# A change to a kernel

A Trainium2 kernel in Tile. Each change is traced through the code before it is run; then its result is given, and at the end why.

## The inputs

From the reference program:

~~~python
D_MODEL = 1024
BATCH = 1
SEQ = 512
DEPTH = 1
DEC_BATCH = 8
DEC_SEQ = 4
PAST_LEN = 4096
PAGE_SIZE = 128
HG_HEADS = 4
HG_DK = 128
HG_DV = 128
HG_CHUNK = 64
MLA_HEADS = 4
QK_NOPE = 128
QK_ROPE = 64
V_DIM = 128
Q_LORA = 768
KV_LORA = 256
ROPE_THETA = 10000.0
Q_BLOCK = 128
D_FF = 2816
EPS = 1e-6
HG_KW = HG_HEADS * HG_DK
HG_WIDTH = HG_HEADS * HG_DV
MLA_WIDTH = MLA_HEADS * V_DIM
MIX_WIDTH = HG_WIDTH + MLA_WIDTH
IN_SIZES = (HG_KW, HG_KW, HG_WIDTH, HG_WIDTH, Q_LORA, KV_LORA, QK_ROPE)
IN_WIDTH = sum(IN_SIZES)
IN_OFFSETS = [int(v) for v in np.cumsum(IN_SIZES)[:-1]]
N_NORMS = 6
kernel_name = "hymba_hgrn2_mla_macaron_step"
_drawn_inputs = setup_inputs
def setup_inputs(seed: int = 0) -> dict:
    key = jax.random.key(seed)
    ks = jax.random.split(key, 20)
    n_pages = PAST_LEN // PAGE_SIZE
    n_used = DEC_BATCH * n_pages
    n_pool = (5 * n_used) // 4
    nrm = lambda k, shape, s: jax.random.normal(k, shape, dtype=jnp.float32) * s
    page_table = jax.random.permutation(ks[5], n_pool)[:n_used].reshape(DEC_BATCH, n_pages).astype(jnp.int32)
    return {
        "x_prompt": nrm(ks[0], (BATCH, SEQ, D_MODEL), 1.0),
        "x_sample": nrm(ks[1], (DEC_BATCH, DEC_SEQ, D_MODEL), 1.0),
        "cache_kv_latent": nrm(ks[2], (DEPTH, n_pool, PAGE_SIZE, KV_LORA), 1.0),
        "cache_k_rope": nrm(ks[3], (DEPTH, n_pool, PAGE_SIZE, QK_ROPE), 1.0),
        "state_hgrn": nrm(ks[4], (DEPTH, DEC_BATCH, HG_HEADS, HG_DK, HG_DV), 0.5),
        "page_table": page_table,
        "hgrn_lb_logits": nrm(ks[6], (DEPTH + 1, HG_KW), 0.5),
        "norm_g": 1.0 + nrm(ks[7], (DEPTH, N_NORMS, D_MODEL), 0.1),
        "w_ffn_gate": nrm(ks[8], (DEPTH, 2, D_MODEL, D_FF), D_MODEL ** -0.5),
        "w_ffn_up": nrm(ks[9], (DEPTH, 2, D_MODEL, D_FF), D_MODEL ** -0.5),
        "w_ffn_down": nrm(ks[10], (DEPTH, 2, D_FF, D_MODEL), D_FF ** -0.5),
        "w_in": nrm(ks[11], (DEPTH, D_MODEL, IN_WIDTH), D_MODEL ** -0.5),
        "q_norm_g": 1.0 + nrm(ks[12], (DEPTH, Q_LORA), 0.1),
        "w_q_up": nrm(ks[13], (DEPTH, Q_LORA, MLA_HEADS, QK_NOPE + QK_ROPE), Q_LORA ** -0.5),
        "kv_norm_g": 1.0 + nrm(ks[14], (DEPTH, KV_LORA), 0.1),
        "w_kv_up": nrm(ks[15], (DEPTH, KV_LORA, MLA_HEADS, QK_NOPE + V_DIM), KV_LORA ** -0.5),
        "hg_norm_g": 1.0 + nrm(ks[16], (DEPTH, HG_DV), 0.1),
        "w_out": nrm(ks[17], (DEPTH, MIX_WIDTH, D_MODEL), MIX_WIDTH ** -0.5),
    }
def setup_inputs(seed=0):
    import zlib
    import numpy as np
    out = dict(_drawn_inputs(seed))
    spreads = {}
    factors = {'cache_k_rope': 3.51, 'q_norm_g': 3.498}
    for name, (base, spread) in spreads.items():
        noise = np.random.default_rng([zlib.crc32(name.encode()), seed]).standard_normal(out[name].shape)
        drawn = base * np.exp(spread * noise) if base else spread * noise
        out[name] = __import__('jax').numpy.asarray(drawn.astype(out[name].dtype))
    for name, factor in factors.items():
        out[name] = (out[name] * factor).astype(out[name].dtype)
    return out
~~~

## The kernel

This version passes the check below. Parts that the changes do not touch are left out, as marked.

~~~python
import numpy as np
from contextlib import ExitStack, contextmanager
import concourse.bass as bass
import concourse.tile as tile
from concourse import mybir
from concourse._compat import with_exitstack
F32 = mybir.dt.float32
F32R = mybir.dt.float32r
BF16 = mybir.dt.bfloat16
I32 = mybir.dt.int32
U8 = mybir.dt.uint8
AF = mybir.ActivationFunctionType
ALU = mybir.AluOpType
AX = mybir.AxisListType
P = 128
D = 1024
KD = D // P
TP = 512
NB = 8
NT = 4
TS = NB * NT
T = TP + TS
HS = (256, T - 256)
HM = max(HS)
DFF = 2816
NF = DFF // P
FCH = (((0, 8), (8, 7), (15, 7)), ((0, 6), (6, 6), (12, 5), (17, 5)))
NH = 4
R = 256
RD = 64
QL = 768
KQ = QL // P
PAST = 4096
PAGE = 128
NPG = PAST // PAGE
ROWS = 8
NBLK = PAST * NB // (P * ROWS)
EPS = 1e-6
SCALE = 1.0 / float(np.sqrt(192.0))
NEG = -1e30
STAG = 4
PJ, PJU = ((0, 0, 0, 0), (2, 2, 2, 9)), 0
NPS, PRT = {"ps": 4, "acc": 4, "pr": 1}, "ps"
USQ, PPOOL = (), 2
JOBS = (0, 1, 2, 6, 7, 8, 3, 4, 5)
CQ, NST = (0, 0, 0, 0, 3), 3
FILL = (3, (6,), 8)
PTB, PEB, QNB = 2, 2, 1
QB, DRATE = 1, 0.8
KHB, STB = 2, 1
NAT_D, NAT_N = 8, 8
POOL_D, POOL_M, POOL_N, POOL_E, POOL_F = 4, 4, 4, 0, 4
LEVELS = (64, 32, 16, 8, 4, 2, 1)
C_ID, C_COS, C_SIN, C_RST, C_CAUS, C_NEW, C_VB, C_P8 = np.cumsum([0, 128, T, T, T, 128, TS, NB]).tolist()
C_W = C_P8 + 1
V_QG, V_KVG, V_HGG, V_LB = 48, 54, 56, 57
V_N = 65
def _constants():
    cf = np.zeros((P, C_W), np.float32)
    p = np.arange(P)
    cf[:, C_ID : C_ID + P] = np.eye(P, dtype=np.float32)
    pos = np.concatenate([np.arange(TP), PAST + np.tile(np.arange(NT), NB)]).astype(np.float32)
    half = RD // 2
# ... lines 64 to 67 left out
    t = np.arange(T)
    cf[:, C_RST : C_RST + T] = np.where(t < TP, t % P != 0, t % NT != 0)[None, :]
    cf[:, C_CAUS : C_CAUS + P] = np.where(p[None, :] <= p[:, None], 0.0, NEG)
    qb, qt = p // (NT * NH), (p // NH) % NT
    s = np.arange(TS)
    ok = (s[None, :] // NT == qb[:, None]) & (s[None, :] % NT <= qt[:, None])
    cf[:, C_NEW : C_NEW + TS] = np.where(ok, 0.0, NEG)
    cf[:, C_VB : C_VB + NB] = p[:, None] // NT == np.arange(NB)[None, :]
    cf[:, C_P8] = p % 16
    cm = np.zeros((P, len(LEVELS) + 1, P), np.float32)
    for i, m in enumerate(LEVELS):
        blk = p // (2 * m)
        up = (p // m) % 2
        cm[:, i] = (blk[:, None] == blk[None, :]) & (up[:, None] == 0) & (up[None, :] == 1)
    cm[:, len(LEVELS)] = np.eye(P, dtype=np.float32)
    return cf, cm
@with_exitstack
# ... lines 85 to 89 left out
):
    nc = tc.nc
    sb = ctx.enter_context(tc.tile_pool(name="sb", bufs=1))
    act = ctx.enter_context(tc.tile_pool(name="act", bufs=1))
    pp = ctx.enter_context(tc.tile_pool(name="pp", bufs=1, space=bass.MemoryType.PSUM))
    dr = ctx.enter_context(tc.tile_pool(name="dr", bufs=1, space=bass.MemoryType.DRAM))
    cur = [sb]
    nc.scalar.preload_act_table_set("natural_log_exp_and_others")
    halves = (slice(0, HS[0]), slice(HS[0], T))
    BOTH = (0, 1)
    def mk(shape, dt, tag, bufs=1, pool=None):
        return (pool or cur[-1]).tile(shape, dt, name=tag, tag=tag, bufs=bufs)
    @contextmanager
    def scope(name):
        with tc.tile_pool(name=name, bufs=1, reuse_waits="tile") as p_:
            cur.append(p_)
            yield p_
            cur.pop()
    def ps(name, tag="ps"):
        return pp.tile([P, 512], F32, name=name, tag=tag, bufs=NPS[tag])
    def f32(ap):
        return ap.bitcast(F32)
    def actslot(name, x, dt=F32, shape=None):
        return mk(shape or [P, KD, HS[x]], dt, name + "ab"[x], pool=act)
    ident = mk([P, P], F32, "ident")
    nc.scalar.dma_start(ident, cf[:, C_ID : C_ID + P])
    h = [actslot("h", x) for x in BOTH]
    def hslices(lo, n):
        out = []
        for x in BOTH:
            o = halves[x].start
            a, b = max(lo, o), min(lo + n, halves[x].stop)
            if a < b:
                out.append((x, slice(a - o, b - o), slice(a - lo, b - lo)))
        return out
# ... lines 125 to 184 left out
    def gcol(j):
        return gv[:, j : j + 1]
    def split(hi, lo, src):
        nc.scalar.copy(hi, src)
        nc.vector.tensor_tensor(lo, src, f32(hi), op=ALU.subtract)
    def tmp(tag, n, bufs=2, pool=sb):
        return mk([P, HM], F32, tag, bufs, pool=pool)[:, :n]
    def sumsq_pe(srcs):
        n = srcs[0].shape[-1]
        pr = ps("pr", PRT)
        for k, s in enumerate(srcs):
            q = tmp("sq1", n)
            nc.scalar.activation(q, s, AF.Square)
            nc.tensor.matmul(pr[:, :n], ones, q, start=k == 0, stop=k == len(srcs) - 1)
        return pr[:, :n]
    def sumsq(srcs, eng=None):
        n = srcs[0].shape[-1]
        acc = tmp("ssq", n)
        for k, s in enumerate(srcs):
            if k == 0:
                nc.scalar.activation(acc, s, AF.Square)
            else:
                q = tmp("sq1", n)
                nc.scalar.activation(q, s, AF.Square)
                (eng or nc.vector).tensor_tensor(acc, acc, q, op=ALU.add)
        return allsum(acc)
    def allsum(acc):
        pr = ps("pr", PRT)
        n = acc.shape[-1]
        nc.tensor.matmul(pr[:, :n], ones, acc, start=True, stop=True)
        return pr[:, :n]
    def rstd(out, ss, n, r=None):
        t = tmp("rs_t", out.shape[-1])
        if r is None:
            nc.scalar.activation(t, ss, AF.Ln, scale=1.0 / n, bias=epst)
            nc.scalar.activation(out, t, AF.Exp, scale=-0.5)
        else:
            nc.vector.tensor_tensor(t, r, r, op=ALU.mult)
            nc.vector.scalar_tensor_tensor(t, ss, 1.0 / n, t, op0=ALU.mult, op1=ALU.mult)
            nc.scalar.activation(t, t, AF.Ln, scale=1.0, bias=epst)
            nc.scalar.activation(t, t, AF.Exp, scale=-0.5)
            nc.vector.tensor_tensor(out, t, r, op=ALU.mult)
    def scaled_split(hi, lo, src, g):
        nc.scalar.mul(hi, src, g)
        nc.vector.scalar_tensor_tensor(lo, src, g, f32(hi), op0=ALU.mult, op1=ALU.subtract)
    def make_u(norm, x):
        h_ = actslot("uh", x, F32R)
        l_ = actslot("ul", x, F32R)
        r = tmp("rn" + "ab"[x], HS[x], 1)
        for k in range(KD):
            scaled_split(h_[:, k], l_[:, k], h[x][:, k], gcol(norm * 8 + k))
        rstd(r, (sumsq_pe if norm in USQ else sumsq)([h[x][:, k] for k in range(KD)]), D)
        return h_, l_, r
    wcnt = [0, 0]
    def weight(srcs, kt, bufs=0):
        w = mk([P, 8, P], F32, "wraw", 3, pool=sb)
        if bufs:
            wh = mk([P, 8, P], F32R, "whx", STAG, pool=st)
            wl = mk([P, 8, P], F32R, "wlx", STAG, pool=st)
        else:
            wh = mk([P, 8, P], F32R, "wh", 2, pool=sb)
            wl = mk([P, 8, P], F32R, "wl", 2, pool=sb)
        n = P // len(srcs)
        for i, s in enumerate(srcs):
            nc.sync.dma_start(w[:, :kt, i * n : (i + 1) * n], s)
        wcnt[0] += 1
        nc.scalar.copy(wh[:, :kt], w[:, :kt])
        eng = nc.gpsimd if wcnt[1] and wcnt[0] % POOL_D < wcnt[1] else nc.vector
        eng.tensor_tensor(wl[:, :kt], w[:, :kt], f32(wh[:, :kt]), op=ALU.subtract)
        return wh, wl, kt
    def mm3(out, pairs):
        n = 0
        last = 3 * len(pairs) - 1
        for (ah, al), (bh, bl) in pairs:
            for a, b in ((ah, bh), (ah, bl), (al, bh)):
                nc.tensor.matmul(out, a, b, start=n == 0, stop=n == last)
                n += 1
    def gemm(wt, act_):
        wh, wl, kt = wt
        acc = ps("acc", "acc")
        n = act_[0].shape[-1]
        mm3(acc[:, :n], [((wh[:, k], wl[:, k]), (act_[0][:, k], act_[1][:, k])) for k in range(kt)])
        return acc[:, :n]
    def wcols(w, k0, kt, c0, n=P):
        return w[k0 * P : (k0 + kt) * P, c0 : c0 + n].rearrange("(k p) f -> p k f", p=P)
    def scale_sq(acc, mT, d, g, norm):
        q = acc if d == 0 else tmp("sq1", acc.shape[-1])
        nc.scalar.activation(q, mT[:, d], AF.Square)
        if d:
            nc.vector.tensor_tensor(acc, acc, q, op=ALU.add)
        nc.scalar.mul(mT[:, d], mT[:, d], g[:, norm * 8 + d : norm * 8 + d + 1])
    def post(x, mT, acc, r):
        s = tmp("s_post", HS[x])
        rstd(s, allsum(acc), D, r)
        yield
        for k in range(0, KD, 2):
            ks = slice(k, k + 2)
            eng = nc.gpsimd if KD - k <= PPOOL else nc.vector
            eng.tensor_tensor(mT[:, ks], mT[:, ks], s[:, None, :].broadcast_to([P, 2, HS[x]]), op=ALU.mult)
            eng.tensor_tensor(h[x][:, ks], h[x][:, ks], mT[:, ks], op=ALU.add)
    def sigmoid(out, z):
        nc.scalar.activation(out, z, AF.Exp, scale=-1.0)
        nc.scalar.activation(out, out, AF.Ln, bias=ones[:, :1])
        nc.scalar.activation(out, out, AF.Exp, scale=-1.0)
    def ffn(i, n_pre, n_post, xs, after=None, pre=None):
        pool = cur[-1]
        yield
        u = pre or {x: make_u(n_pre, x) for x in xs}
        r2 = {}
        for x in xs:
            r2[x] = u[x][2]
        yield
        mT = {x: actslot("m", x) for x in xs}
        ends = []
        for c, (f0, nf) in enumerate(FCH[i]):
            hh = {x: mk([P, FCH[i][0][1], HS[x]], F32R, "hh" + "ab"[x], pool=pool) for x in xs}
            hl = {x: mk([P, FCH[i][0][1], HS[x]], F32R, "hl" + "ab"[x], pool=pool) for x in xs}
            for j in range(nf):
                f = f0 + j
                wg_ = weight([wcols(w_g[i], 0, KD, f * P)], KD)
                ga = {x: gemm(wg_, u[x]) for x in xs}
                wu_ = weight([wcols(w_u[i], 0, KD, f * P)], KD)
                up = {x: gemm(wu_, u[x]) for x in xs}
                for x in xs:
                    s = tmp("sil", HS[x], 3, pool)
                    t = tmp("sit", HS[x], 2, pool)
                    nc.vector.tensor_tensor(s, ga[x], r2[x], op=ALU.mult)
                    sigmoid(t, s)
                    nc.vector.tensor_tensor(s, s, t, op=ALU.mult)
                    nc.vector.tensor_tensor(s, s, up[x], op=ALU.mult)
                    split(hh[x][:, j], hl[x][:, j], s)
                yield
            last = c == len(FCH[i]) - 1
            if last:
                sacc = {x: tmp("ssm" + "ab"[x], HS[x], 1, pool) for x in xs}
            groups = [(d,) for d in range(KD)] if not last or len(xs) == 1 else [(d,) for d in range(KD - STAG)] + [tuple(range(KD - STAG, KD))]
            for grp in groups:
                wts = {d: weight([wcols(w_d[i], f0, nf, d * P)], nf, bufs=len(grp) > 1) for d in grp}
                for x in xs:
                    for d in grp:
                        acc = gemm(wts[d], (hh[x], hl[x]))
                        if c == 0:
                            nc.scalar.copy(mT[x][:, d], acc)
                        else:
                            nc.vector.tensor_tensor(mT[x][:, d], mT[x][:, d], acc, op=ALU.add)
                        if last:
                            scale_sq(sacc[x], mT[x], d, gq, n_post)
                    if last and grp is groups[-1]:
                        ends.append((x, post(x, mT[x], sacc[x], u[x][2])))
                        next(ends[-1][1])
                yield
        for x, p in ends:
            next(p, None)
            if after:
                after(x)
    stg = ExitStack()
    st = stg.enter_context(tc.tile_pool(name="st", bufs=1, side="right", reuse_waits="tile"))
    with scope("ffn0"):
        U = [None, None]
        hsp = [dr.tile([P, KD, HS[x]], F32, name="hsp%d" % x, tag="hsp%d" % x) for x in BOTH]
        def pre_mix(x):
            nc.sync.dma_start(hsp[x], h[x])
            U[x] = make_u(2, x)
        for _ in ffn(0, 0, 1, BOTH, pre_mix):
            pass
    wcnt[1] = POOL_M
    oT = [actslot("m", x) for x in BOTH]
    def unspill(x):
        h[x] = mk([P, KD, HS[x]], F32, ("q0", "hb")[x], pool=act)
        nc.sync.dma_start(h[x], hsp[x])
    dK = ctx.enter_context(tc.tile_pool(name="dk", bufs=1))
    qsT = mk([P, 3, NB, NT, NH], F32, "qsT", pool=dK)
    kss = mk([P, 3, TS], F32, "kss", pool=dK)
    cns = mk([TS, R], F32, "cns", pool=dK)
    q2 = qsT.rearrange("p j b t h -> p j (b t h)")
    def project(x):
        unspill(x)
        oh = actslot("uh", x, F32R)
        ol = actslot("ul", x, F32R)
        for k in range(KD):
            split(oh[:, k], ol[:, k], oT[x][:, k])
        yield
        mT = actslot("m", x)
        sacc = tmp("ssp", HS[x], 1, dK)
        for d in range(KD):
            acc = gemm(weight([wcols(w_o, 0, KD, d * P)], KD), (oh, ol))
            nc.scalar.copy(mT[:, d], acc)
            scale_sq(sacc, mT, d, gv, 3)
            yield
        yield from post(x, mT, sacc, None)
    def store(x):
        for i in range(5):
            n = P if i < 4 else TS
            for x_, src, dst in hslices(i * P, n):
                if x_ != x:
                    continue
                m = src.stop - src.start
                yt = mk([P, D], F32, "yt", 2)
                for q in range(2):
                    py = ps("py")
                    for k in range(4):
                        nc.tensor.transpose(py[:m, k * P : (k + 1) * P], h[x][:, 4 * q + k, src], ident)
                    nc.scalar.copy(yt[:m, q * 512 : (q + 1) * 512], py[:m])
                nc.sync.dma_start(y_p[i * P + dst.start : i * P + dst.stop, :] if i < 4 else y_s, yt[:m])
    with scope("mix") as mx_:
        Kh = mk([P, 3, T], F32R, "ha", pool=act)
        zkv = mk([P, 3, T], F32, "hb", pool=act)
        zc, krz = zkv[:, :2], zkv[:, 2]
        trig = mk([P, NH * HS[1]], F32, "trig")[:, : 2 * T].rearrange("p (i t) -> p i t", i=2)
        nc.scalar.dma_start(trig, cf[:, C_COS : C_COS + 2 * T].rearrange("p (i t) -> p i t", i=2))
        cosT, sinT = trig[:, 0], trig[:, 1]
        Cnh = mk([P, 4, R], F32R, "Cnh")
        Cnl = mk([P, 4, R], F32R, "Cnl")
        q0 = mk([P, 2, KQ, HS[0]], F32R, "q0", pool=act)
        q1 = mk([P, 2, KQ, HS[1]], F32R, "q1")
        qh, ql = (q0[:, 0], q1[:, 0]), (q0[:, 1], q1[:, 1])
        s_q = [mk([P, HS[x]], F32, "s_q%d" % x) for x in BOTH]
        def zgemm(srcs):
            w = weight(srcs, KD)
            return [gemm(w, U[x]) for x in BOTH]
        def cq(j, a, x):
            scaled_split(qh[x][:, j], ql[x][:, j], a, gcol(V_QG + j))
            q = tmp("sq1", HS[x])
            nc.scalar.activation(s_q[x] if j == 0 else q, a, AF.Square)
            if j:
                nc.vector.tensor_tensor(s_q[x], s_q[x], q, op=ALU.add)
        def kvz(j, a, x):
            nc.scalar.copy(zkv[:, j, halves[x]], a)
        def job(i):
            if i < KQ:
                return [wcols(w_in, 0, KD, 2048 + i * P)], cq, i
            i -= KQ
            if i < 2:
                return [wcols(w_in, 0, KD, 2816 + i * P)], kvz, i
            return [wcols(w_in, 0, KD, 3072, RD)] * 2, kvz, i
        jobs = iter(JOBS)
        def more(n):
            for i in [i for _, i in zip(range(n), jobs)]:
                srcs, ev, j = job(i)
                for x, a in enumerate(zgemm(srcs)):
                    ev(j, a, x)
        first = [(weight(srcs, KD, True), ev, j) for srcs, ev, j in (job(next(jobs)) for _ in range(NST))]
        for x in BOTH:
            for w, ev, j in first:
                ev(j, gemm(w, U[x]), x)
        stg.close()
        def rope(dst, src):
            sw = mk([P, T], F32, "rp_sw")
            for a in range(4):
                b = a ^ 1
                nc.scalar.copy(sw[32 * a : 32 * a + 32], src[32 * b : 32 * b + 32])
            nc.vector.tensor_tensor(sw, sw, sinT, op=ALU.mult)
            nc.vector.tensor_tensor(dst, src, cosT, op=ALU.mult)
            nc.vector.tensor_tensor(dst, dst, sw, op=ALU.add)
        def hgrn(hd):
            def zcol(z, off):
                a = zgemm([wcols(w_in, 0, KD, off + hd * P)])
                for x, hs in enumerate(halves):
                    nc.vector.tensor_tensor(z[:, hs], a[x], U[x][2], op=ALU.mult)
            q = mk([P, T], F32, "g_q", 2)
# ... lines 445 to 473 left out
            A = mk([P, 4, P], F32, "g_A")
# ... lines 475 to 477 left out
            for l, m in enumerate(LEVELS + (0,)):
                if m:
                    n = (T if m <= 2 else TP) // (2 * m)
                    E = mk([P, T], F32, "g_E", 2)
                    X = mk([P, T], F32, "g_X", 2)
                    def v4(t):
                        return t[:, : n * 2 * m].rearrange("p (n t m) -> p n t m", t=2, m=m)
# ... lines 485 to 524 left out
            S = None
            for c in range(4):
# ... lines 527 to 537 left out
                S = S2
# ... lines 539 to 567 left out
        with scope("at2"):
# ... lines 569 to 575 left out
            Q = [(qh[x], ql[x]) for x in BOTH]
            with scope("kv"):
# ... lines 578 to 600 left out
                for j in range(2):
                    split(uvh[:, j], uvl[:, j], wv[:, j])
                more(9)
                for x in BOTH:
                    rstd(s_q[x], allsum(s_q[x]), QL, U[x][2])
                for g in range(2):
                    w = weight([wq[:, :, 2 * g + i, P:] for i in range(2)], KQ)
                    a = [gemm(w, Q[x]) for x in BOTH]
                    qz = mk([P, T], F32, "qz")
                    for x, hs in enumerate(halves):
                        nc.vector.tensor_tensor(qz[:, hs], a[x], s_q[x], op=ALU.mult)
                    qr = mk([P, T], F32, "qr")
                    rope(qr, qz)
                    split(qrh[:, g], qrl[:, g], qr)
                    for i in range(2):
                        nc.scalar.copy(qsT[0:RD, 2, :, :, 2 * g + i], qr[i * RD : (i + 1) * RD, TP:].rearrange("p (b t) -> p b t", b=NB))
                cna = mk([P, 5, R + RD], F32, "uha", pool=act)
                for i in range(5):
                    n = P if i < 4 else TS
                    po = ps("po")
                    for j, (s, m) in enumerate(((ckT[:, 0], P), (ckT[:, 1], P), (krT[0:RD], RD))):
                        nc.tensor.transpose(po[:n, j * P : j * P + m], s[:, i * P : i * P + n], ident[:m, :m])
                    cn = cna[:, i]
                    nc.scalar.copy(cn[:n], po[:n, : R + RD])
                    if i < 4:
                        split(Cnh[:, i], Cnl[:, i], cn[:, :R])
                    else:
                        nc.vector.tensor_copy(cns, cn[:n, :R])
                    dst = (ckv_p[i * P : (i + 1) * P], kr_p[i * P : (i + 1) * P]) if i < 4 else (ckv_s, kr_s)
                    nc.sync.dma_start(dst[0], cn[:n, :R])
                    nc.sync.dma_start(dst[1], cn[:n, R:])
                for j in range(2):
                    nc.vector.tensor_copy(kss[:, j], ckT[:, j, TP:])
                nc.vector.tensor_copy(kss[0:RD, 2], krT[0:RD, TP:])
            att = ExitStack()
            att.enter_context(scope("at3"))
            qlt = {}
            qnb = mk([P, NH, HS[1]], F32, "trig", pool=mx_)
            def prep(hd):
                w = weight([wq[:, :, hd, :P]], KQ)
                a = [gemm(w, Q[x]) for x in BOTH]
                qn = tmp("qn", HS[0], QNB, cur[-1])
                nc.vector.tensor_tensor(qn, a[0], s_q[0], op=ALU.mult)
                nc.vector.tensor_tensor(qnb[:, hd], a[1], s_q[1], op=ALU.mult)
                absorb(hd, 0, qn)
            def absorb(hd, x, qn):
                n = HS[x]
                qnh = mk([P, HM], F32R, "qnh", QNB)[:, :n]
                qnl = mk([P, HM], F32R, "qnl", QNB)[:, :n]
                split(qnh, qnl, qn)
                if hd % 2 == 0:
                    qlt[x, hd // 2] = actslot(("ul", "uh")[hd // 2], 1, F32R, [P, 2, 2, 2, n])
                qlr = qlt[x, hd // 2][:, hd % 2]
                for j in range(2):
                    a = ps("acc", "acc")
                    js = slice(j * P, (j + 1) * P)
                    mm3(a[:, :n], [((ukh[:, hd, js], ukl[:, hd, js]), (qnh, qnl))])
                    split(qlr[:, 0, j], qlr[:, 1, j], a[:, :n])
                    if x == 1:
                        nc.scalar.copy(qsT[:, j, :, :, hd], a[:, n - TS : n].rearrange("p (b t) -> p b t", b=NB))
            def soft(hd, x):
                qlr = qlt[x, hd // 2][:, hd % 2]
                qlh, qll = qlr[:, 0], qlr[:, 1]
                r0 = (hd % 2) * RD
                q0 = 2 * x
                ss, pes = {}, {}
                for qt in (q0, q0 + 1):
                    qs = slice(qt * P, (qt + 1) * P)
                    ls = slice((qt - q0) * P, (qt - q0 + 1) * P)
                    N = (qt + 1) * P
                    s = ss[qt] = ps("s")
                    n = 0
                    for j in range(3):
                        if j < 2:
                            qq = (qlh[:, j, ls], qll[:, j, ls])
                            kk = (Kh[:, j, :N], Kl[:, j, :N])
                        else:
                            qq = (qrh[r0 : r0 + RD, hd // 2, qs], qrl[r0 : r0 + RD, hd // 2, qs])
                            kk = (Kh[r0 : r0 + RD, 2, :N], Kl[r0 : r0 + RD, 2, :N])
                        for a_, b_ in ((0, 0), (0, 1), (1, 0)):
                            nc.tensor.matmul(s[:, :N], qq[a_], kk[b_], start=n == 0, stop=False, skip_group_check=True)
                            n += 1
                    nc.tensor.matmul(s[:, qt * P : N], idb, causb, start=False, stop=True, skip_group_check=True)
                for qt in (q0, q0 + 1):
                    N = (qt + 1) * P
                    s = ss[qt]
                    mx = mk([P, 1], F32, "mx", 2, pool=sb)
                    nc.vector.tensor_reduce(mx, s[:, :N], axis=AX.X, op=ALU.max)
                    nc.vector.tensor_scalar_mul(mx, mx, -SCALE)
                    pe = pes[qt] = mk([P, TP], F32, "pe", PEB)
                    sm = mk([P, 1], F32, "sm", 2, pool=sb)
                    nc.scalar.activation(pe[:, :N], s[:, :N], AF.Exp, scale=SCALE, bias=mx, accum_out=sm)
                    nc.vector.reciprocal(sm, sm)
                    nc.vector.tensor_scalar_mul(pe[:, :N], pe[:, :N], sm)
                return pes
            def value(hd, x, pes):
                q0 = 2 * x
                PTh = mk([P, 4, 2 * P], F32R, "PTh", PTB)
                PTl = mk([P, 4, 2 * P], F32R, "PTl", PTB)
                for qt in (q0, q0 + 1):
                    tp = ps("tp")
                    for k in range(qt + 1):
                        nc.tensor.transpose(tp[:, k * P : (k + 1) * P], pes[qt][:, k * P : (k + 1) * P], ident)
                    ds = slice((qt - q0) * P, (qt - q0 + 1) * P)
                    split(PTh[:, : qt + 1, ds], PTl[:, : qt + 1, ds], tp.rearrange("p (k t) -> p k t", k=4)[:, : qt + 1])
                olh = mk([P, 2, 2 * P], F32R, "olh")
                oll = mk([P, 2, 2 * P], F32R, "oll")
                for j in range(2):
                    o = ps("o")
                    n = 0
                    js = slice(j * P, (j + 1) * P)
                    for k in range(q0 + 2):
                        lo = P if k == q0 + 1 else 0
                        for a_, b_ in ((Cnh, PTh), (Cnh, PTl), (Cnl, PTh)):
                            nc.tensor.matmul(o[:, lo : 2 * P], a_[:, k, js], b_[:, k, lo:], start=n == 0, stop=n == 3 * q0 + 5, skip_group_check=True)
                            n += 1
                    split(olh[:, j], oll[:, j], o[:, : 2 * P])
                yield
                o = ps("o")
                mm3(o[:, : 2 * P], [((uvh[:, j, hd], uvl[:, j, hd]), (olh[:, j], oll[:, j])) for j in range(2)])
                nc.scalar.copy(oT[x][:, NH + hd, : 2 * P], o[:, : 2 * P])
            pend = []
            def flush():
                for g in pend:
                    next(g, None)
                pend.clear()
            def attend(hd, x, mid=None):
                sv = soft(hd, x)
                if mid:
                    mid()
                flush()
                v = value(hd, x, sv)
                next(v)
                pend.append(v)
            for hd in range(NH):
                prep(hd)
            for hd in range(NH):
                attend(hd, 0, (lambda: absorb(hd - 2, 1, qnb[:, hd - 2])) if hd >= 2 else None)
            flush()
            pj = project(0)
            next(pj)
            def mid(hd):
                if hd < 2:
                    absorb(hd + 2, 1, qnb[:, hd + 2])
                for _ in range(PJ[0][hd]):
                    next(pj, None)
            for hd in range(NH):
                attend(hd, 1, lambda: mid(hd))
                for _ in range(PJ[1][hd]):
                    next(pj, None)
            if PJU:
                u4 = make_u(4, 0)
            flush()
            if not PJU:
                u4 = make_u(4, 0)
            att.close()
    def start(g):
        next(g)
        return g
    ffa = ExitStack()
    ffa.enter_context(scope("ffa"))
    gb = ffn(1, 4, 5, (0,), pre={0: u4})
    next(gb)
    with scope("dec"):
        o3 = mk([P, 3, 2, P], F32, "o3")
        L3 = mk([P, 3, P], F32, "L3")
        m3 = mk([P, 3, P], F32, "m3")
        qbd = [mk([P, 10, P], F32R, "qbd%d" % i) for i in range(QB)]
        for q in qbd:
            nc.gpsimd.memset(f32(q), 0.0)
        qrep = mk([P, 10, P], F32, "qrep")
        cbs = mk([P, 2, 2, 2, R], F32R, "cbs"), mk([P, 2, 2, 2, R], F32R, "hb", pool=act)
        cbuf = [cbs[i % 2][:, i // 2] for i in range(4)]
        def decode_prep():
            for j in range(10):
                for g in range(4):
                    src = q2[(j % 4) * 32 : (j % 4) * 32 + 32, j // 4]
                    if g % 2:
                        nc.scalar.copy(qrep[g * 32 : g * 32 + 32, j], src)
                    else:
                        nc.vector.tensor_copy(qrep[g * 32 : g * 32 + 32, j], src)
        def decode_new():
            s = ps("s")
            for j in range(3):
                kk = P if j < 2 else RD
                nc.tensor.matmul(s[:, :TS], q2[:kk, j], kss[:kk, j], start=j == 0, stop=False)
            nc.tensor.matmul(s[:, :TS], idb, newb, start=False, stop=True)
            mx = mk([P, 1], F32, "mx", 2, pool=sb)
            nc.vector.tensor_reduce(mx, s[:, :TS], axis=AX.X, op=ALU.max)
            mxb = mk([P, 2, P], F32, "mxb")
            nc.vector.tensor_copy(mxb[:, 0], mx.broadcast_to([P, P]))
            mxs = mk([P, 1], F32, "mxs")
            nc.vector.tensor_scalar_mul(mxs, mx, -SCALE)
            pn = mk([P, TS], F32, "pn")
            sm = mk([P, 1], F32, "sm", 2, pool=sb)
            nc.scalar.activation(pn, s[:, :TS], AF.Exp, scale=SCALE, bias=mxs, accum_out=sm)
            nc.vector.tensor_copy(mxb[:, 1], sm.broadcast_to([P, P]))
            b_ = ps("b")
            for i in range(2):
                nc.tensor.matmul(b_[:, i * P : (i + 1) * P], mxb[:, i], ident, start=True, stop=True)
            nc.vector.tensor_copy(m3[:, 2], b_[:, :P])
            nc.vector.tensor_copy(L3[:, 2], b_[:, P : 2 * P])
            tp = ps("tp")
            nc.tensor.transpose(tp[:TS, :P], pn, ident)
            pnT = mk([TS, P], F32, "pnT")
            nc.vector.tensor_copy(pnT, tp[:TS, :P])
            o = ps("o")
            for j in range(2):
                nc.tensor.matmul(o[:, j * P : (j + 1) * P], cns[:, j * P : (j + 1) * P], pnT, start=True, stop=True)
            nc.vector.tensor_copy(o3[:, 2], o.rearrange("p (j q) -> p j q", j=4)[:, :2])
        slots = ("uhb", "ulb", "ha")
        def decode():
            for b in range(NB):
                q = qbd[b % QB]
                bs = slice(b * 16, b * 16 + 16)
                for g in range(4):
                    gs = slice(g * 32, g * 32 + 32)
                    split(q[gs, :, g * 32 : g * 32 + 16], q[gs, :, g * 32 + 16 : g * 32 + 32], qrep[gs, :, bs])
                for i in range(2):
                    s = ps("s")
                    craws = []
                    for g in range(2):
                        blk = 4 * b + 2 * i + g
                        craw = mk([P, ROWS, R], F32, slots[blk % 3], pool=act)
                        craws.append(craw)
                        rraw = mk([P, ROWS, RD], F32, "rraw", 2)
                        off = bass.IndirectOffsetOnAxis(ap=idx[:, blk : blk + 1], axis=0)
                        nc.gpsimd.indirect_dma_start(craw.rearrange("p a r -> p (a r)"), None, pool_c, off)
                        nc.gpsimd.indirect_dma_start(rraw.rearrange("p a r -> p (a r)"), None, pool_r, off)
                        native = (4 * b + 2 * i + g) % NAT_D < NAT_N
                        kh = mk([P, ROWS, 10, 32], F32 if native else F32R, "kh", KHB)
                        if native:
                            nc.vector.transpose(kh[:, :, :8].rearrange("p a j k -> p a (j k)"), craw)
# ... lines 834 to 839 left out
                        for e in range(2):
                            es = slice(4 * e, 4 * e + 4)
                            kr = mk([P, 4, 320], F32, "kr")
                            nc.vector.transpose(kr[:, :, :R], craw[:, es])
                            nc.vector.transpose(kr[:, :, R:], rraw[:, es])
                            kv_ = kr.rearrange("p a (j k) -> p a j k", k=32)
                            split(kh[:, es], kl[:, es], kv_)
                        n = 0
                        for j in range(10):
# ... lines 849 to 865 left out
                    nc.tensor.matmul(pb[:, :16], ones[:16, :], dg, start=True, stop=True)
                    mb = m3[:, i, bs]
                    nc.vector.tensor_copy(mb, pb[:, :16])
                    nc.vector.tensor_tensor(s1, s1, mb[:, None, :].broadcast_to([P, 16, 16]), op=ALU.subtract)
                    nc.scalar.activation(s1, s1, AF.Exp, scale=SCALE)
                    pq = mk([P, 16, 32], F32R, "pq", STB)
                    split(pq[:, :, :16], pq[:, :, 16:], s1)
                    yield
                    o = ps("o")
                    for c in range(16):
                        if c % 2 == 0:
                            ch, cl = (cbuf[(c // 2) % 4][:, i] for i in range(2))
                            split(ch, cl, craws[c // 8][:, c % 8 : c % 8 + 2])
                        last = c == 15
                        nc.tensor.matmul(o[:32, :R], pq[:, c], ch[:, c % 2], start=c == 0, stop=False, skip_group_check=True)
# ... lines 881 to 887 left out
                    for g in range(4):
                        nc.scalar.copy(o3[g * 32 : g * 32 + 32, i, :, bs], ofv[:, :, g])
                        nc.scalar.copy(L3[g * 32 : g * 32 + 32, i, bs], of[:, 8])
                    yield
        def decode_end():
            uvf = actslot("uh", 1, F32, [P, 2, NH, P])
            for j in range(2):
                nc.sync.dma_start(uvf[:, j], w_kv[j * P : (j + 1) * P].rearrange("p (h c) -> p h c", h=NH)[:, :, P:])
            mM = mk([P, P], F32, "mM")
            nc.vector.tensor_tensor(mM, m3[:, 0], m3[:, 1], op=ALU.max)
# ... lines 898 to 901 left out
            nc.vector.tensor_tensor(mM, L3[:, 0], L3[:, 1], op=ALU.add)
            nc.vector.tensor_tensor(mM, mM, L3[:, 2], op=ALU.add)
            nc.vector.reciprocal(mM, mM)
            nc.vector.tensor_tensor(m3, m3, mM[:, None, :].broadcast_to([P, 3, P]), op=ALU.mult)
            for i in range(3):
                nc.vector.tensor_tensor(o3[:, i], o3[:, i], m3[:, i : i + 1].broadcast_to([P, 2, P]), op=ALU.mult)
            nc.vector.tensor_tensor(o3[:, 0], o3[:, 0], o3[:, 1], op=ALU.add)
            nc.vector.tensor_tensor(o3[:, 0], o3[:, 0], o3[:, 2], op=ALU.add)
            ov = o3[:, 0].rearrange("p j (b t h) -> p j h (b t)", b=NB, t=NT)
            o = ps("o")
            for hd in range(NH):
                for j in range(2):
                    nc.tensor.matmul(o[:, hd * TS : (hd + 1) * TS], uvf[:, j, hd], ov[:, j, hd], start=j == 0, stop=j == 1)
            nc.vector.tensor_copy(oT[1][:, NH:, HS[1] - TS :], o[:, :P].rearrange("p (h t) -> p h t", h=NH))
        wcnt[1] = POOL_N
        decode_prep()
        decode_new()
        ga = decode()
        na, nb = 4 * 16, int((22 + 32) * DRATE)
        ia = ib = 0
        while ia < na:
            if ia * nb <= ib * na:
                next(ga, None)
                ia += 1
            else:
                next(gb, None)
                ib += 1
        for _ in ga:
            pass
        decode_end()
    wcnt[1] = POOL_E
    def tail_a():
        yield from gb
        store(0)
    with scope("fin"):
        gB = ffn(1, 4, 5, (1,))
        next(gB)
        ta = tail_a()
        def fill(n):
            for _ in range(n):
                next(ta, None)
        gp = project(1)
        next(gp)
        fill(FILL[0])
        for d, _ in enumerate(gp):
            fill(d in FILL[1])
        next(gB)
        wcnt[1] = POOL_F
        fill(FILL[2])
        wcnt[1] = POOL_E
        for _ in ta:
            pass
        for _ in gB:
# ... lines 955 to 957 left out
_OUTS = [
    ((TP, D), (1, TP, D)), ((TS, D), (NB, NT, D)),
    ((TP, R), (1, 1, TP, R)), ((TP, RD), (1, 1, TP, RD)), ((NH, P, P), (1, 1, NH, P, P)),
    ((TS, R), (1, NB, NT, R)), ((TS, RD), (1, NB, NT, RD)), ((NB, NH, P, P), (1, NB, NH, P, P)),
]
def _arrays(inputs):
# ... lines 964 to 966 left out
    return {
        "x_p": g["x_prompt"].reshape(TP, D),
        "x_s": g["x_sample"].reshape(TS, D),
        "pool_c": g["cache_kv_latent"].reshape(-1, ROWS * R),
        "pool_r": g["cache_k_rope"].reshape(-1, ROWS * RD),
        "state": g["state_hgrn"].reshape(NB, NH, P, P),
        "ptl": np.ascontiguousarray(np.repeat(g["page_table"].reshape(NBLK, 8), 16, axis=1).T),
        "vecs": np.ascontiguousarray(vecs),
# ... lines 975 to 977 left out
        "w_in": g["w_in"].reshape(D, -1),
        "w_q": g["w_q_up"].reshape(QL, NH * 192),
        "w_kv": g["w_kv_up"].reshape(R, NH * 256),
        "w_o": g["w_out"].reshape(D, D),
        "cf": cf,
        "cm": cm,
    }
def kernel(**inputs):
# ... lines 986 to 990 left out
    args = [nc.dram_tensor(n, a.shape, mybir.dt.from_np(a.dtype), kind="ExternalInput").ap() for n, a in arrays.items()]
    for i, (shape, _) in enumerate(_OUTS):
        args.append(nc.dram_tensor(f"out_{i}", shape, F32, kind="ExternalOutput").ap())
# ... lines 994 to 998 left out
~~~

## The check

Each version is built for the chip and then run in the instruction-level simulator with its race detector on. The run must end, and the outputs must be finite and agree with the reference within bounds. A version can fail by a data race, a semaphore race, a deadlock, NaN or inf, wrong values, a read of memory that it has not written, or a refusal by the build. The simulator fills memory that was never written with NaN and refuses most reads of bytes that still belong to an earlier tile. Tile gives a tile its slot at its first write; tiles of one tag take their slots in the order in which the code first writes them, while other ready work may be reordered; a deadlock over slots is found when the kernel is built.

## Change 1, to the kernel above

~~~diff
--- before.py
+++ after.py
@@ -39,13 +39,15 @@
 SCALE = 1.0 / float(np.sqrt(192.0))
 NEG = -1e30
 STAG = 4
-PJ, PJU = ((0, 0, 0, 0), (2, 2, 2, 9)), 0
+PJ, DORD = (0, 0, 0, 0, 2, 2, 2, 2), "jdjun"
+DP = 6
+PJ0, LOOK = 4, 1
 NPS, PRT = {"ps": 4, "acc": 4, "pr": 1}, "ps"
 USQ, PPOOL = (), 2
 JOBS = (0, 1, 2, 6, 7, 8, 3, 4, 5)
 CQ, NST = (0, 0, 0, 0, 3), 3
 FILL = (3, (6,), 8)
-PTB, PEB, QNB = 2, 2, 1
+PTB, PEB, QNB = 1, 2, 2
 QB, DRATE = 1, 0.8
 KHB, STB = 2, 1
 NAT_D, NAT_N = 8, 8
@@ -289,7 +291,7 @@
     def ffn(i, n_pre, n_post, xs, after=None, pre=None):
         pool = cur[-1]
         yield
-        u = pre or {x: make_u(n_pre, x) for x in xs}
+        u = {x: make_u(n_pre, x) for x in xs} if pre is None else pre
         r2 = {}
         for x in xs:
             r2[x] = u[x][2]
@@ -396,7 +398,7 @@
         Cnh = mk([P, 4, R], F32R, "Cnh")
         Cnl = mk([P, 4, R], F32R, "Cnl")
         q0 = mk([P, 2, KQ, HS[0]], F32R, "q0", pool=act)
-        q1 = mk([P, 2, KQ, HS[1]], F32R, "q1")
+        q1 = mk([P, 2, KQ, HS[1]], F32R, "q1", pool=dK)
         qh, ql = (q0[:, 0], q1[:, 0]), (q0[:, 1], q1[:, 1])
         s_q = [mk([P, HS[x]], F32, "s_q%d" % x) for x in BOTH]
         def zgemm(srcs):
@@ -663,7 +665,9 @@
                 qlh, qll = qlr[:, 0], qlr[:, 1]
                 r0 = (hd % 2) * RD
                 q0 = 2 * x
-                ss, pes = {}, {}
+                ss = {}
+                pe_t = mk([P, 896], F32, "pe", PEB)
+                pes = {q0: pe_t[:, : (q0 + 1) * P], q0 + 1: pe_t[:, (q0 + 1) * P : (2 * q0 + 3) * P]}
                 for qt in (q0, q0 + 1):
                     qs = slice(qt * P, (qt + 1) * P)
                     ls = slice((qt - q0) * P, (qt - q0 + 1) * P)
@@ -687,7 +691,7 @@
                     mx = mk([P, 1], F32, "mx", 2, pool=sb)
                     nc.vector.tensor_reduce(mx, s[:, :N], axis=AX.X, op=ALU.max)
                     nc.vector.tensor_scalar_mul(mx, mx, -SCALE)
-                    pe = pes[qt] = mk([P, TP], F32, "pe", PEB)
+                    pe = pes[qt]
                     sm = mk([P, 1], F32, "sm", 2, pool=sb)
                     nc.scalar.activation(pe[:, :N], s[:, :N], AF.Exp, scale=SCALE, bias=mx, accum_out=sm)
                     nc.vector.reciprocal(sm, sm)
@@ -724,61 +728,63 @@
                 for g in pend:
                     next(g, None)
                 pend.clear()
-            def attend(hd, x, mid=None):
-                sv = soft(hd, x)
-                if mid:
-                    mid()
+            for hd in range(NH):
+                prep(hd)
+            dq = mk([P, 2, KQ * HS[1]], F32R, "q1", pool=dK)
+            qbd = [dq[:, 0, : 10 * P].rearrange("p (j q) -> p j q", j=10)]
+            qrep = f32(dq[:, 1, : 10 * P]).rearrange("p (j q) -> p j q", j=10)
+            nc.gpsimd.memset(f32(qbd[0]), 0.0)
+            def decode_prep():
+                for j in range(10):
+                    for g in range(4):
+                        src = q2[(j % 4) * 32 : (j % 4) * 32 + 32, j // 4]
+                        if g % 2:
+                            nc.scalar.copy(qrep[g * 32 : g * 32 + 32, j], src)
+                        else:
+                            nc.vector.tensor_copy(qrep[g * 32 : g * 32 + 32, j], src)
+            def qsplit(b):
+                q = qbd[b % QB]
+                bs = slice(b * 16, b * 16 + 16)
+                for g in range(4):
+                    gs = slice(g * 32, g * 32 + 32)
+                    split(q[gs, :, g * 32 : g * 32 + 16], q[gs, :, g * 32 + 16 : g * 32 + 32], qrep[gs, :, bs])
+            heads = [(hd, x) for x in BOTH for hd in range(NH)]
+            pe_ = [soft(*heads[i]) for i in range(LOOK)]
+            pj = None
+            for i, (hd, x) in enumerate(heads):
+                if i + LOOK < len(heads):
+                    pe_.append(soft(*heads[i + LOOK]))
+                k = i + LOOK - 2
+                if 0 <= k < NH:
+                    absorb(k, 1, qnb[:, k])
                 flush()
-                v = value(hd, x, sv)
+                if i == PJ0:
+                    pj = project(0)
+                    next(pj)
+                v = value(hd, x, pe_[i])
                 next(v)
                 pend.append(v)
-            for hd in range(NH):
-                prep(hd)
-            for hd in range(NH):
-                attend(hd, 0, (lambda: absorb(hd - 2, 1, qnb[:, hd - 2])) if hd >= 2 else None)
+                if i == DP:
+                    decode_prep()
+                    qsplit(0)
+                for _ in range(PJ[i]):
+                    next(pj, None)
             flush()
-            pj = project(0)
-            next(pj)
-            def mid(hd):
-                if hd < 2:
-                    absorb(hd + 2, 1, qnb[:, hd + 2])
-                for _ in range(PJ[0][hd]):
-                    next(pj, None)
-            for hd in range(NH):
-                attend(hd, 1, lambda: mid(hd))
-                for _ in range(PJ[1][hd]):
-                    next(pj, None)
-            if PJU:
-                u4 = make_u(4, 0)
-            flush()
-            if not PJU:
-                u4 = make_u(4, 0)
             att.close()
     def start(g):
         next(g)
         return g
     ffa = ExitStack()
     ffa.enter_context(scope("ffa"))
-    gb = ffn(1, 4, 5, (0,), pre={0: u4})
+    u4 = {}
+    gb = ffn(1, 4, 5, (0,), pre=u4)
     next(gb)
     with scope("dec"):
         o3 = mk([P, 3, 2, P], F32, "o3")
         L3 = mk([P, 3, P], F32, "L3")
         m3 = mk([P, 3, P], F32, "m3")
-        qbd = [mk([P, 10, P], F32R, "qbd%d" % i) for i in range(QB)]
-        for q in qbd:
-            nc.gpsimd.memset(f32(q), 0.0)
-        qrep = mk([P, 10, P], F32, "qrep")
         cbs = mk([P, 2, 2, 2, R], F32R, "cbs"), mk([P, 2, 2, 2, R], F32R, "hb", pool=act)
         cbuf = [cbs[i % 2][:, i // 2] for i in range(4)]
-        def decode_prep():
-            for j in range(10):
-                for g in range(4):
-                    src = q2[(j % 4) * 32 : (j % 4) * 32 + 32, j // 4]
-                    if g % 2:
-                        nc.scalar.copy(qrep[g * 32 : g * 32 + 32, j], src)
-                    else:
-                        nc.vector.tensor_copy(qrep[g * 32 : g * 32 + 32, j], src)
         def decode_new():
             s = ps("s")
             for j in range(3):
@@ -813,9 +819,8 @@
             for b in range(NB):
                 q = qbd[b % QB]
                 bs = slice(b * 16, b * 16 + 16)
-                for g in range(4):
-                    gs = slice(g * 32, g * 32 + 32)
-                    split(q[gs, :, g * 32 : g * 32 + 16], q[gs, :, g * 32 + 16 : g * 32 + 32], qrep[gs, :, bs])
+                if b:
+                    qsplit(b)
                 for i in range(2):
                     s = ps("s")
                     craws = []
@@ -914,11 +919,18 @@
                     nc.tensor.matmul(o[:, hd * TS : (hd + 1) * TS], uvf[:, j, hd], ov[:, j, hd], start=j == 0, stop=j == 1)
             nc.vector.tensor_copy(oT[1][:, NH:, HS[1] - TS :], o[:, :P].rearrange("p (h t) -> p h t", h=NH))
         wcnt[1] = POOL_N
-        decode_prep()
-        decode_new()
         ga = decode()
+        for d in DORD:
+            if d == "n":
+                decode_new()
+            elif d == "j":
+                next(pj, None)
+            elif d == "u":
+                u4[0] = make_u(4, 0)
+            else:
+                next(ga)
         na, nb = 4 * 16, int((22 + 32) * DRATE)
-        ia = ib = 0
+        ia, ib = DORD.count("d"), 0
         while ia < na:
             if ia * nb <= ib * na:
                 next(ga, None)
~~~

### Trace

1. The hunks, in order.
   - Constants: `PJ` becomes flat and `DORD="jdjun"`, `DP=6`, `PJ0=4`, `LOOK=1` are new. `PTB` goes 2→1 and `QNB` 1→2.
   - `ffn`: `pre or {...}` becomes a test on `None`.
   - `q1` moves from the mix pool to `dK`.
   - `soft`: one `pe_t` [P, 896] per head replaces two [P, 512] tiles.
   - Attention: `attend`/`mid` become a loop with lookahead. `dq` takes tag `q1` and carries `qbd` and `qrep`. `qsplit(0)` moves into attention.
   - Decode: `u4` is filled late, `decode` skips the split at b=0, and `DORD` drives the end of `project(0)`, the first decode step, `make_u` and `decode_new`.

2. `pe_t` widths. For x=0, q0=0: `pes[0]` is columns 0:128 and `pes[1]` is 128:384, widths 128 and 256. For x=1, q0=2: `pes[2]` is 0:384 and `pes[3]` is 384:896, widths 384 and 512. Each equals N=(qt+1)*128, so `pe[:, :N]` fills its slice and `value` reads only k ≤ qt inside it. The two slices are disjoint and end exactly at 896.

3. Does the lookahead run out of `pe` slots (`PEB=2`)? First writes go soft0, soft1 (i=0), value0's transposes, soft2 (i=1), value1, and so on up to soft7 at i=6. Soft2 takes the slot of soft0, whose last readers are the transposes before `yield` in value0, emitted at i=0. The reader always precedes the next writer in code, so no cycle forms.

4. `PTB=1`: all matmuls reading `PTh`/`PTl` sit before `value`'s `yield`, so the next head's splits only wait for earlier code. The unwritten corner (k=q0+1, first 128 columns) is skipped by `lo = P if k == q0 + 1 else 0`. `olh`/`oll` have one buffer; their second-half reader runs in `flush()`, which stands before `v = value(hd, x, pe_[i])`. That closes it.

5. Query tiles `qlt`. `absorb(k,1)` uses k=i-1, so k=0..3 at i=1..4. Tag `ulb`: qlt[0,0] is read by soft(0,0) before the loop and soft(1,0) at i=0; its successor qlt[1,0] is first written at i=1. Tag `uhb`: qlt[0,1] is read by soft(2,0) at i=1 and soft(3,0) at i=2; qlt[1,1] is first written at i=3. Forward reads: soft(0,1) at i=3 needs absorb(0,1) at i=1; soft(1,1) at i=4 needs i=2; soft(2,1) at i=5 needs i=3; soft(3,1) at i=6 needs i=4. Every producer leads its reader by two trips.

6. `project(0)` starts at i=4 after `flush()`. That flush finishes value(3,0), which writes `oT[0][:, NH+3]`; the others were finished at i=1..3. So the splits of `oT[0]` read complete data. `unspill` takes tag `q0`, last read in `prep`, which is done. Its `mT` takes `ma` from `oT[0]` on the second `next`, after the splits.

7. Is `pj` advanced far enough? `PJ` gives two steps at each of i=4..7: eight, i.e. d=0..7. The first `j` reaches the `yield` in `post`; the second runs the update of `h[0]` to the end, and `next(pj, None)` absorbs the stop. Only then does `u` call `make_u(4, 0)`, so `u4` is made from the finished `h[0]`.

8. Late `u4`. `gb` gets the dict object; the first `next(gb)` stops at the bare `yield` before `u` is evaluated. The new test `pre is None` keeps an empty dict from being replaced. `u4[0]` is set in the `DORD` loop, and the second `next(gb)` is in the `while`. Key 0 is the only one in `xs=(0,)`. `gB` passes no `pre` and still builds its own.

9. `dq` on tag `q1`. Both tiles are 2*6*288*4 = 13824 bytes. The first is read by `gemm(w, Q[x])` in the rope loop and in `prep`; the memset follows all four preps. Tile orders the memset behind that release. Each half has 1728 elements and the views take 10*128 = 1280, so `qbd` and `qrep` do not overlap. The pool `dK` outlives the decode.

10. Does `decode_prep` at i=6 read unwritten `qsT`? Rows of j//4 = 0 and 1 come from `absorb(hd,1)`, complete at i=4. For j=8, 9 it reads rows 0..63 of plane 2, written by `nc.scalar.copy(qsT[0:RD, 2, ...])` in the kv scope. All ten `qrep` blocks over four groups are written before `qsplit(0)`. The memset zeroes the rest of `qbd`. `split` inputs start on the same `gs` partitions, so the Trainium skill's VectorE rule on two SBUF inputs in different quadrants is not touched. For b≥1 `qsplit(b)` overwrites the same buffer as the old code, and Tile orders it after the matmuls of b-1.

11. Decode order. The first `d` opens a decode `s` in tag `ps` (4 slots) and leaves it live across a yield. Then `j` writes nothing in PSUM, `u` takes one `pr`, and `n` takes s, b, tp, o. Could the fifth wait on the live `s` for ever? Slots come from a free pool, and each of these tiles is freed by readers emitted close behind it: `pr` by `rstd`, new `s` by its exp, `b` by two copies, `tp` by `pnT`. Three slots serve them in turn. `decode_new` writes plane 2 of `m3`, `L3`, `o3`, while decode writes planes 0 and 1. `decode_end` comes later, and `ia` starts at 1 so the count of 64 steps holds. Some of `decode` is left out; where its first yield falls is not shown, but the slot argument does not need it.

12. Craw slots `uhb`, `ulb`, `ha`: their predecessors are qlt[1,1], qlt[1,0] and `Kh`, all last read by soft(·,1), at latest i=6. The first `d` runs after `att.close()`.

13. Space. at3: pe +3072, qn/qnh/qnl +3456, PT -8192, so it shrinks by 1664 bytes. mix plus `dK` is unchanged by the move. dec loses 10240 and inherits 13824 in `dK`: +3584. Printed dec tiles come to about 43 KB after the loss, plus 19 KB for ffa and 18 KB for `dK`, some 80 KB. The attention stage (mix 15 KB, the at2 names about 25 KB, at3 about 26 KB, `dK` 18 KB) is about 84 KB on the same base. fin holds about 29 KB against dec's 43 KB. The full total cannot be formed because lines are left out, but the grown stage stays below one that already fits.

14. Names and PSUM rules. `qbd`, `qrep`, `qsplit`, `pj` are function-level names, bound before `decode` runs. The memset is a GpSimd write to SBUF, and no new GpSimd operand is in PSUM. Matmul groups keep their start flags.

15. Weighing. No fault was found. The riskiest new access is `qrep`/`qbd` in the reused `q1` slot, written during attention; it is closed by the memset standing after the `prep` loop and by `absorb(3,1)` at i=4 preceding `DP=6`. What stays open is a space total that cannot be formed exactly. The forecast is that the version passes.

Verdict before the run: it passes the check (chance of passing: 86 in 100).

### Result

The version passed the check.

## Why change 1 passed

A near version read memory that it had not written, or went out of bounds:

~~~text
RuntimeError: Attempt to read data for sbuf tensor ma_4705 (id: 408) accessed memory that's potentially conflicting with
  - ma_298 (line 103, id: 58)
~~~

From that version to this one:

~~~diff
--- before.py
+++ after.py
@@ -48,5 +48,5 @@
 CQ, NST = (0, 0, 0, 0, 3), 3
 FILL = (3, (6,), 8)
-PTB, PEB, QNB = 1, 2, 1
+PTB, PEB, QNB = 1, 2, 2
 QB, DRATE = 1, 0.8
 KHB, STB = 2, 1
@@ -753,7 +753,4 @@
             pj = None
             for i, (hd, x) in enumerate(heads):
-                if i == PJ0:
-                    pj = project(0)
-                    next(pj)
                 if i + LOOK < len(heads):
                     pe_.append(soft(*heads[i + LOOK]))
@@ -762,4 +759,7 @@
                     absorb(k, 1, qnb[:, k])
                 flush()
+                if i == PJ0:
+                    pj = project(0)
+                    next(pj)
                 v = value(hd, x, pe_[i])
                 next(v)
~~~

The place where the near version broke is the start of `project(0)`. Its first `next(pj)` runs `split(oh[:, k], ol[:, k], oT[x][:, k])` for k=0..7, so it reads all eight blocks of `oT[0]`. Block 7, `NH + hd` with hd=3, is written only by the last line of `value`, after that generator's `yield`. At i=4 the pending generator is value(3,0), and `flush()` runs it to the end. In this version `flush()` stands before `if i == PJ0:`, so the write precedes the splits.

The near version had the `PJ0` block at the top of the trip, before that `flush()`, so the splits read block 7 while nothing had written it. Its message fits: a read of `ma_4705` hits bytes still conflicting with `ma_298`, and `oT[0]` carries tag `ma`, which the feed-forward `mT` used earlier. That these two ids are those tiles is likely, as the message names only the tag. The other difference, `QNB` 1→2, concerns tags `qn`, `qnh` and `qnl`, which the message does not name.

The deciding rule comes from the code order and the message: Tile can order a read only behind a write already issued in the code. On a chip, block 7 would likely hold stale values (not run).

The trace in hindsight. Step 6 decided it: it named `flush()` before `project(0)` and the write of `oT[0][:, NH+3]`. Recounted: values 0 to 3 of x=0 finish at i=1, 2, 3 and 4, as stated. 

Step 15 ranked the `qrep`/`qbd` reuse of `q1` as the riskiest access, whereas the near run shows the `flush()` order as a place that did break.

Step 11 rests partly on left-out lines of `decode`, and step 13's total on left-out tiles. The pass settles both doubts for the build and the simulator: no slot deadlock, and the space fits.

To carry over. When a change moves the start of a generator that reads a whole tile, check that every deferred generator still owing a block of that tile has been run to its end earlier in the code.
